# A change to a kernel

A Trainium2 kernel in raw Bass. Each change is traced through the code before it is run; then its result is given, and at the end why.

## The inputs

From the reference program:

~~~python
D_MODEL = 1024
BATCH = 1
SEQ = 256
DEPTH = 2
CHUNK = 64
N_MIXERS = 2
N_LAYERS_A = (DEPTH + 1) // 2
N_LAYERS_B = DEPTH // 2
SGU_BLOCK = 128
SGU_WIDTH = 2 * D_MODEL
SGU_GROUPS = 16
SGU_GROUP_DIM = SGU_WIDTH // SGU_GROUPS
RWKV_HEAD_DIM = 64
RWKV_HEADS = D_MODEL // RWKV_HEAD_DIM
DECAY_LORA = 64
AAA_LORA = 64
MV_LORA = 32
GATE_LORA = 128
FFN_HIDDEN = 4 * D_MODEL
RMS_EPS = 1e-6
LN_EPS = 1e-5
GN_EPS = 64e-5
DEPTH_2 = 1
ATTN_HEADS = 8
HEAD_DIM = 64
ATTN_WIDTH = ATTN_HEADS * HEAD_DIM
Q_BLOCK = 128
POOL_WINDOWS = (2, 4, 8, 16)
POOL_GROUPS = len(POOL_WINDOWS)
POOL_WIDTH = D_MODEL - ATTN_WIDTH
POOL_GROUP_DIM = POOL_WIDTH // POOL_GROUPS
IN_WIDTH = 3 * ATTN_WIDTH + ATTN_HEADS + POOL_WIDTH
N_EXPERT_GROUPS = 4
EXPERTS_PER_GROUP = 8
TOP_K_EXPERT = 2
D_EXPERT = 256
N_MOD = 6
EPS = 1e-6
NEG_INF = -1e30
FGATE_BIAS_INIT = 3.0
_drawn_inputs = setup_inputs
def setup_inputs(seed=0):
    out = dict(first_inputs(seed))
    for name, value in second_inputs(seed + 1).items():
        if name != "x":
            out[name + "_2"] = value
    return out
def setup_inputs(seed=0):
    import zlib
    import numpy as np
    out = dict(_drawn_inputs(seed))
    spreads = {}
    factors = {'sgu_b_in': 4.034,
     'sgu_ln_g': 3.485,
     'sgu_ln_b': 6.029,
     'rwkv_w_lora_a': 8.0,
     'rwkv_w_lora_b': 8.0,
     'rwkv_a0': 3.892,
     'rwkv_k_k': 4.035,
     'rwkv_k_a': 3.482,
     'rwkv_ln_g': 4.721,
     'rwkv_ln_b': 7.67,
     'norm_mix_g_2': 8.0,
     'norm_ffn_g_2': 4.723,
     'norm_final_g_2': 8.534,
     'b_fgate_2': 37.508,
     'pool_scale_2': 2.828,
     'b_router_group_2': 8.0,
     'b_router_expert_2': 8.0}
    for name, (base, spread) in spreads.items():
        noise = np.random.default_rng([zlib.crc32(name.encode()), seed]).standard_normal(out[name].shape)
        drawn = base * np.exp(spread * noise) if base else spread * noise
        out[name] = __import__('jax').numpy.asarray(drawn.astype(out[name].dtype))
    for name, factor in factors.items():
        out[name] = (out[name] * factor).astype(out[name].dtype)
    return out
~~~

## The kernel

This version passes the check below. Parts that the changes do not touch are left out, as marked.

~~~python
from contextlib import ExitStack
import numpy as np
import concourse.bass as bass
from concourse import mybir
F32 = mybir.dt.float32
F32R = mybir.dt.float32r
ALU = mybir.AluOpType
ACT = mybir.ActivationFunctionType
AX = mybir.AxisListType
P = 128
SEQ, D = 256, 1024
TT = SEQ // P
KT = D // P
# ... lines 14 to 18 left out
NCH = SEQ // CH
AH = 8
AW = AH * HD
PG = 4
WINDOWS = (2, 4, 8, 16)
NORMS = [0, 1, 2, 3, 4, "f", 5, "g"]
NG, NE = 4, 8
EXPERTS = NG * NE
DE = 256
NMOD = 6
CAP = 32
# ... lines 30 to 35 stand in the diff
RING = 4
AHEAD = 3
SLOT = 2048
STAGES = [("sgu_v", 8), ("sgu_u", 8), ("sgu_out", 8), ("ffn0", 32), ("rwkv_k", 4), ("rwkv_r", 4),
          ("rwkv_v", 4), ("rwkv_o", 4), ("ffn1", 32), ("in2", 8), ("out2", 4)]
FIRST, PIECES = {}, 0
for _name, _count in STAGES:
    FIRST[_name] = PIECES
    PIECES += _count
COLS = [("norm_mix0", 8), ("norm_mix1", 8), ("norm_ffn0", 8), ("norm_ffn1", 8), ("b_in_u", 16),
        ("sgu_ln_g", 16), ("sgu_ln_b", 16), ("mu", 48), ("w0", 8), ("a0", 8), ("k_k", 8),
# ... lines 47 to 51 left out
CONSTS = [("ident", 128), ("ones", 128), ("strict_lower", 64), ("strict_upper", 64),
# ... lines 53 to 59 left out
def shape_constants():
# ... lines 61 to 63 left out
    put("ident", np.eye(P))
# ... lines 65 to 78 left out
    half = np.arange(P)[:, None] // HD
# ... lines 80 to 93 left out
def attention_constants():
# ... lines 95 to 100 left out
    for odd in range(2):
        base = ODD * odd
        rows[base + AH:base + 2 * AH, 0] = 1.0
        rows[base:base + AH, 1] = 1.0
        for j in range(AH // 2):
            h = 2 * j + odd
# ... lines 107 to 116 left out
def build(nc, a, out):
    with ExitStack() as ctx:
        sems = {}
        def sem(name):
            if name not in sems:
                sems[name] = ctx.enter_context(nc.semaphore(name))
            return sems[name]
# ... lines 124 to 133 left out
        X = sb("X", TT * D)
# ... lines 135 to 145 left out
        Xv = X[:, :].rearrange("p (t d) -> p t d", t=TT)
# ... lines 147 to 157 left out
        ident = cc("ident")
# ... lines 159 to 235 left out
        gates = slot(10).rearrange("p (m d) -> p m d", m=2)
# ... lines 237 to 260 left out
        moe_index = nc.alloc_sbuf_tensor_at("moe_index", [P, EXTRA + 1], mybir.dt.int32, offset=where[0])
        where[0] += 64
        assert where[0] <= nc.sbuf_usable_end, where[0]
        iota = small[:, 384:640]
        slots12 = scr[:, 0:4].rearrange("p (w t) -> p w t", w=2)
        wslot = scr[:, 128:132].rearrange("p (b n) -> p b n", b=2)
        G12 = slot(8)[:, 0:4 * OCT].rearrange("p (w t n) -> p w t n", w=2, t=TT)
        Gw = [slot(8)[:, (4 + 2 * b) * OCT:(6 + 2 * b) * OCT] for b in range(2)]
        token_weight = [arena[:, 11 * SLOT + 204 + 2 * w:11 * SLOT + 206 + 2 * w] for w in range(2)]
        Grs = [slot_r(f"Gr{b}", 9, TT * OCT, TT * OCT * b) for b in range(2)]
        GrT = [tiles(g[:, :], TT) for g in Grs]
        scatter = [slot_r(f"scatter{b}", 9, TT * OCT, TT * OCT * (b + 2)) for b in range(2)]
        picked = [tiles(slot(4 + b)) for b in range(2)]
        e_silu = slot(6)[:, 0:DE].rearrange("p (k f) -> p k f", k=2)
        e_hid = slot(6)[:, DE:2 * DE].rearrange("p (k f) -> p k f", k=2)
        e_hidT = slot(6)[:, 2 * DE:3 * DE].rearrange("p (k s) -> p k s", k=2)
# ... lines 277 to 285 left out
        w_e = [[sb(f"w_e{b}{j}", SLOT, at=ring_at + 4 * SLOT * (3 * b + j)) for j in range(3)] for b in range(4)]
        gate_ahead = [[w_e[0][0][:, :], slot(7)], [w_e[1][0][:, :], slot(1)]]
        Yh, Yl = slot_r("Yh", 0, D), slot_r("Yl", 0, D, D)
# ... lines 289 to 294 left out
        ps = ctx.enter_context(nc.psum_tensor("ps", [P, 8, 512], F32))
# ... lines 296 to 301 left out
        def part(b):
# ... lines 303 to 324 left out
        def _(sp):
# ... lines 326 to 332 left out
            sp.dma_start(ident, a["consts"][:, CST["ident"]:CST["ident"] + P]).then_inc(sem("ident_in"), 16)
# ... lines 334 to 399 left out
            def gate_part_ahead(b, step, v):
                sp.dma_start(gate_ahead[b][step % 2].rearrange("p (o n) -> p o n", o=1),
                             w_expert[0][:, bass.ds(v, 1), :]).then_inc(sem(f"w_ahead{step % 2}"), 16)
            def four_loads(step, v, after_next=None):
                sp.wait_ge(sem("expert_gate_mm"), step)
# ... lines 405 to 412 left out
                sp.wait_ge(sem("gate_up_mm"), step)
                for b in range(FOUR):
                    expert_part(1, b, v[b])
                sp.wait_ge(sem("down_mm"), 2 * step)
# ... lines 417 to 433 left out
            last = EXPERTS // FOUR - 1
# ... lines 435 to 437 left out
            sp.wait_ge(sem("moe_index"), 1)
            more = sp.value_load(moe_index[0:1, EXTRA:EXTRA + 1], min_val=0, max_val=EXTRA)
# ... lines 440 to 450 left out
        def _(pool):
            def lo(n, i=None):
                pool.wait_ge(hi_done, n + 1 if i is None else i * RING + (n + 1))
                pool.tensor_tensor(wlo[n % RING][:, :], raw[n % RING][:, :],
                                   whi[n % RING][:, :].bitcast(F32), ALU.subtract).then_inc(lo_done, 1)
# ... lines 456 to 484 left out
        def _(act):
            def hi(n, i=0, per=0):
# ... lines 487 to 496 left out
                act.activation(whi[n % RING][:, :], raw[n % RING][:, :], ACT.Copy).then_inc(hi_done, 1)
# ... lines 498 to 563 left out
            def ffn(layer, n):
# ... lines 565 to 591 left out
                if layer == 1:
# ... lines 593 to 596 left out
                    for odd in range(2):
                        act.activation(wf_part(0, odd), w_f, ACT.Copy).then_inc(sem("c_sigmoid"), 1)
# ... lines 599 to 602 left out
                act.activation(one_less[:, 0:24], mu[:, 24:48], ACT.Copy, scale=-1.0, bias=1.0).then_inc(sem("lora_mid"), 1)
# ... lines 604 to 615 left out
            def rwkv():
# ... lines 617 to 631 left out
                act.activation(r_mid[64:128, :], ps[64:128, 2, 0:SEQ], ACT.Copy).then_inc(sem("lora_mid"), 1)
# ... lines 633 to 652 left out
                def r_copies(c):
                    act.wait_ge(used, MIX + 4 + c + 1)
                    act.activation(r_r[:, 2 * c:2 * c + 2, :], ps[:, 4 + c, :].rearrange("p (f n) -> p f n", f=2),
                                   ACT.Copy).then_inc(sem("rwkv_copied"), 1)
# ... lines 657 to 706 left out
                for q in range(4):
                    act.activation(r_ktm[:, q // 2, by_heads(q), :], turned(4 + q).rearrange("p (h s) -> p h s", h=8),
                                   ACT.Copy).then_inc(sem("turned"), 1)
                for q in range(4):
                    act.activation(r_AU[:, q // 2, by_heads(q), 0, :], turned(8 + q).rearrange("p (h s) -> p h s", h=8),
                                   ACT.Copy).then_inc(sem("turned"), 1)
                for q in range(4):
                    act.activation(r_gT[:, 2 * q:2 * q + 2, :], turned(12 + q).rearrange("p (f n) -> p f n", f=2), ACT.Copy
# ... lines 715 to 720 left out
                for q in range(4):
                    act.activation(r_AU[:, q // 2, by_heads(q), 1, :], turned(20 + q).rearrange("p (h s) -> p h s", h=8),
                                   ACT.Copy).then_inc(sem("turned"), 1)
                for b in range(8):
                    t, q = b // 4, b % 4
                    act.wait_ge(sem("PS_mm"), b + 1)
                    act.activation(r_PS[:, t, 4 * q:4 * q + 4, :, :],
                                   ps[:, (b + 4) % 8, :].rearrange("p (h w s) -> p h w s", h=4, w=2), ACT.Copy
# ... lines 729 to 740 left out
                for q in range(4):
                    act.wait_ge(sem("y_gated"), q + 1)
                    act.activation(ChT[:, 2 * q:2 * q + 2, :], ps[:, 4 + q, :].rearrange("p (f n) -> p f n", f=2), ACT.Copy
# ... lines 744 to 747 left out
            def gates_and_mixer():
                act.wait_ge(sem("ada_used"), 27)
                act.dma_start(gates[:, 0, :], a["b_ada_2"][:, 2 * D:3 * D].to_broadcast([P, D])
                              ).then_inc(sem("gate_in"), 16)
                act.dma_start(gates[:, 1, :], a["b_ada_2"][:, 5 * D:6 * D].to_broadcast([P, D])
# ... lines 753 to 781 left out
                for c in range(4):
                    act.wait_ge(used, IN + c + 1)
                    act.activation((qT if c < 2 else kT)[:, 2 * (c % 2):2 * (c % 2) + 2, :],
                                   ps[:, 4 + c, :].rearrange("p (f n) -> p f n", f=2), ACT.Copy,
# ... lines 786 to 794 left out
                def exponentials(p):
                    for h in (2 * p, 2 * p + 1):
                        act.wait_ge(sem("att_max"), h + 1)
                        for t, at in ((0, slice(0, P)), (1, slice(P, 3 * P))):
# ... lines 799 to 802 left out
                def token_copies(dst, first):
                    for t in range(TT):
                        act.activation(dst[:, t, :], ps[:, first + t, :], ACT.Copy).then_inc(sem("in2_copied"), 1)
                def pool_high(g):
                    act.wait_ge(sem("pmix_mm"), g + 1)
                    act.activation(C2hT[:, 4 + g, :], ps[:, 6 + g % 2, SEQ:2 * SEQ], ACT.Copy, scale=colv("pool_scale", g)
# ... lines 809 to 826 left out
                for j in range(2):
                    act.wait_ge(sem("att_tp"), j + 1)
                    act.activation(C2h[:, 512 * j:512 * (j + 1)], ps[:, 6 + j, :], ACT.Copy).then_inc(sem("c2_hi"), 1)
            def moe():
                act.dma_start(iota, a["iota"]).then_inc(sem("iota_in"), 16)
# ... lines 832 to 834 left out
                for t in range(TT):
                    act.activation(XhT[:, t, :], x_normal[:, t, :], ACT.Copy).then_inc(sem("x_hi"), 1)
                act.dma_start(finrow, a["norm_final_g_2"].unsqueeze(0).to_broadcast([P, D])
                              ).then_inc(sem("fin_in"), 16)
                act.wait_ge(sem("ro_logits"), 1)
                act.activation(ro[:, 72:80], ro[:, 72:80], ACT.Exp).then_inc(sem("ro_exp"), 1)
                act.wait_ge(sem("ro_logits"), 2)
                act.activation(ro[:, 200:202], ro[:, 200:202], ACT.Exp).then_inc(sem("ro_exp"), 1)
                def copy_picked(buf, part, bank):
                    for f in range(2):
                        k = 2 * part + f
                        ins = act.activation(picked[buf][:, k, :], ps[:, bank, OCT * f:OCT * (f + 1)],
                                             ACT.Identity, scale=gain2[:, 8 + k:9 + k], bias=modcol[:, 24 + k:25 + k])
                    ins.then_inc(sem("picked"), 1)
# ... lines 849 to 876 stand in the diff
            ffn(1, FIRST["ffn1"])
            gates_and_mixer()
            moe()
        @block.vector
        def _(dve):
            chained = [0]
            chain = sem("dve_chain")
            def do(ins):
                chained[0] += 1
                ins.then_inc(chain, 1)
            def settle():
                dve.wait_ge(chain, chained[0])
            def scales(m):
                for t in range(TT):
# ... lines 891 to 896 left out
                    else:
                        dve.tensor_scalar(tiles(diag[:, :], TT)[:, t, :], ident, rstd[:, t:t + 1], None, ALU.mult
                                          ).then_inc(sem("norm_xn"), 1)
            def lows(m, gain):
                for j in range(KT):
                    dve.wait_ge(sem("norm_hi"), 4 * m + j // 2 + 1)
                    dve.scalar_tensor_tensor(HlT[:, j, :], ps[:, 4 + j // 2, 256 * (j % 2):256 * (j % 2 + 1)], gain(j),
                                             HhT[:, j, :].bitcast(F32), ALU.mult, ALU.subtract
                                             ).then_inc(sem("norm_h"), 1)
            def add_to_x(name, parts, last):
                before = ACC_BEFORE[name] + (21 if name in ("ffn0", "ffn1") else 0)
                for b in parts:
                    if b < 3:
                        dve.wait_ge(acc_done, before + b + 1)
                    else:
                        dve.wait_ge(used, last)
                    dve.tensor_tensor(part(b), ps[:, b, :], part(b), ALU.add).then_inc(x_part, 1)
# ... lines 914 to 918 left out
            dve.tensor_tensor(wlo[0][:, :], raw[0][:, :], whi[0][:, :].bitcast(F32), ALU.subtract).then_inc(lo_done, 1)
# ... lines 920 to 952 left out
            for t in range(TT):
                dve.tensor_scalar(v[:, t, :], v[:, t, :], bna[:, 2 * t:2 * t + 1], rstd[:, t:t + 1],
                                  ALU.subtract, ALU.mult).then_inc(sem("v_norm"), 1)
# ... lines 956 to 969 left out
            def gate_low(q):
                at = slice(512 * (q % 2), 512 * (q % 2) + 512)
                dve.wait_ge(sem("gate_hi"), q + 1)
                dve.tensor_tensor(Al[:, at], ps[:, 4 + q % 4, :], Ah[:, at].bitcast(F32), ALU.subtract
# ... lines 974 to 980 left out
            def ffn(layer):
# ... lines 982 to 984 left out
                def squared(i, j):
# ... lines 986 to 990 left out
                    dve.tensor_tensor(Fl[:, 512 * j:512 * (j + 1)], hidden, Fh[:, 512 * j:512 * (j + 1)].bitcast(F32),
                                      ALU.subtract).then_inc(sem("ffn_hid"), 1)
# ... lines 993 to 997 left out
                def low(n):
                    dve.wait_ge(hi_done, n + 1)
                    dve.tensor_tensor(wlo[n % RING][:, :], raw[n % RING][:, :], whi[n % RING][:, :].bitcast(F32), ALU.subtract
                                      ).then_inc(lo_vector, 1)
                def ada(r, j):
                    unit = 3 * r + j
                    at, k = unit // KT, unit % KT
                    section, buf = macc[:, SLOT * at:SLOT * (at + 1)], slot(8 + j)
                    dve.wait_ge(sem(f"ada_in{j}"), 16 * r + 16)
                    if k == 0:
                        ins = dve.tensor_scalar(section, buf, cact[:, k:k + 1], None, ALU.mult)
                    else:
                        dve.wait_ge(sem("ada_used"), unit + 3)
                        ins = dve.scalar_tensor_tensor(section, buf, cact[:, k:k + 1], section, ALU.mult, ALU.add)
# ... lines 1012 to 1025 left out
                if layer == 1:
# ... lines 1027 to 1034 left out
                    for odd in range(2):
                        dve.wait_ge(sem("c_sigmoid"), 2 + odd)
# ... lines 1037 to 1048 left out
            def rwkv():
# ... lines 1050 to 1087 left out
                dve.tensor_tensor(slot(5), slot(6), slot(5), ALU.subtract).then_inc(sem("cum_excl"), 1)
# ... lines 1089 to 1173 left out
                def beside(lv, i):
# ... lines 1175 to 1184 left out
                    if lv == 3:
# ... lines 1186 to 1188 left out
                        dve.tensor_tensor(v, v, per_eight(mean, i), ALU.subtract).then_inc(sem("v_parts"), 1)
# ... lines 1190 to 1239 left out
                for pair in ((0, 1), (2, 3)):
                    for b in pair:
                        dve.wait_ge(sem("y_sq"), b + 1)
                        dve.tensor_reduce(var[:, 8 * b:8 * (b + 1)], eight(r_sq, b), AX.X, ALU.add).then_inc(sem("gn_var"), 1)
# ... lines 1244 to 1259 left out
                def low(q):
                    dve.wait_ge(sem("y_hi"), q + 1)
                    dve.tensor_tensor(ClT[:, 2 * q:2 * q + 2, :], ps[:, 4 + q, :].rearrange("p (f n) -> p f n", f=2),
                                      ChT[:, 2 * q:2 * q + 2, :].bitcast(F32), ALU.subtract).then_inc(sem("rwkv_T"), 1)
# ... lines 1264 to 1288 left out
            def gated_add(before, last):
                tmp = tiles(slot(4), 4)
                for b in range(4):
                    if b < 3:
                        dve.wait_ge(acc_done, before + b + 1)
                    else:
                        dve.wait_ge(used, last)
# ... lines 1296 to 1298 left out
                    dve.tensor_tensor(part(b), part(b), tmp[:, b, :], ALU.add).then_inc(x_part, 1)
            def mixer2():
# ... lines 1301 to 1400 left out
                for j in range(2):
                    dve.wait_ge(sem("c2_hi"), 4 + j + 1)
                    dve.tensor_tensor(C2l[:, 512 * j:512 * (j + 1)], ps[:, 6 + j, :], C2h[:, 512 * j:512 * (j + 1)].bitcast(F32),
                                      ALU.subtract).then_inc(sem("c2_lo"), 1)
                settle()
                gated_add(ACC_BEFORE["out2"], PIECES)
            def moe():
# ... lines 1408 to 1416 left out
                prod = ro[:, 256:256 + TT * EXPERTS].rearrange("p (t g e) -> p t g e", t=TT, g=NG)
                comb = ro[:, 384:384 + TT * EXPERTS].rearrange("p (t g e) -> p t g e", t=TT, g=NG)
# ... lines 1419 to 1423 left out
                def first_max(dst, src, top_value, n):
                    desc = cc("descending", 8 - n, n).unsqueeze(1).to_broadcast([P, TT, n])
                    step(dst, src, spread(top_value, n), ALU.is_equal)
                    step(dst, dst, desc, ALU.mult)
                    do(dve.tensor_reduce(rank, dst, AX.X, ALU.max))
                    settle()
                    step(dst, dst, spread(rank, n), ALU.is_equal)
# ... lines 1431 to 1433 left out
                do(dve.tensor_reduce(gmax, lg, AX.X, ALU.max))
                settle()
                dve.tensor_tensor(gexp, lg, spread(gmax, NG), ALU.subtract).then_inc(sem("ro_logits"), 1)
                first_max(gone, lg, gmax, NG)
                step(prod, le, gone.unsqueeze(3).to_broadcast([P, TT, NG, NE]), ALU.mult)
                do(dve.tensor_reduce(sel, prod.rearrange("p t g e -> p t e g"), AX.X, ALU.add))
                settle()
                do(dve.tensor_reduce(m1, sel, AX.X, ALU.max))
# ... lines 1442 to 1445 left out
                do(dve.tensor_reduce(m2, work, AX.X, ALU.max))
                settle()
                dve.tensor_tensor(e2, m2, m1, ALU.subtract).then_inc(sem("ro_logits"), 1)
# ... lines 1449 to 1453 left out
                over, limit = ro[:, 576:800].rearrange("p (n e) -> p n e", e=EXPERTS), ro[:, 960:967]
                table = ro[:, 256:256 + EXTRA * EXPERTS].rearrange("p (o e) -> p o e", e=EXPERTS)
                index = ro[:, 968:968 + EXTRA]
# ... lines 1457 to 1463 left out
                do(dve.tensor_scalar(base, iota[:, 0:EXPERTS], float(CAP), None, ALU.mult))
                do(dve.tensor_scalar(limit, iota[:, 1:8], float(CAP), None, ALU.mult))
                for t in range(TT):
                    dve.wait_ge(sem("x_hi"), t + 1)
                    do(dve.tensor_tensor(XlT[:, t, :], x_normal[:, t, :], XhT[:, t, :].bitcast(F32), ALU.subtract))
# ... lines 1469 to 1473 left out
                do(dve.tensor_scalar(beyond, at_slot, float(CAP), None, ALU.is_gt))
                do(dve.tensor_tensor(over, count.unsqueeze(1).to_broadcast([P, 7, EXPERTS]),
                                     limit.unsqueeze(2).to_broadcast([P, 7, EXPERTS]), ALU.is_gt))
                settle()
                do(dve.tensor_reduce(extra, over.rearrange("p n e -> p e n"), AX.X, ALU.add))
                settle()
                do(dve.tensor_tensor_scan(upto, cc("ones", 0, EXPERTS), extra, 0.0, ALU.mult, ALU.add))
                settle()
                do(dve.tensor_tensor(first, upto, extra, ALU.subtract))
                settle()
                do(dve.tensor_scalar(first, first, float(CAP), float(EXPERTS * CAP - CAP), ALU.mult, ALU.add))
                settle()
                do(dve.tensor_tensor(first, first, base, ALU.subtract))
                settle()
                def per_token(ap):
                    return ap.unsqueeze(1).to_broadcast([P, TT, EXPERTS])
# ... lines 1490 to 1494 left out
                for n, dst in enumerate((sel1, sel2)):
                    do(dve.tensor_reduce(slots12[:, n, :], dst, AX.X, ALU.add))
                settle()
                do(dve.tensor_scalar(slots12, slots12, 1.0, None, ALU.subtract))
                settle()
                for t in range(TT):
                    do(dve.tensor_scalar(G12[:, 1, t, :], iota, slots12[:, 1, t:t + 1], None, ALU.is_equal))
                settle()
                for t in range(TT):
                    ins = dve.scalar_tensor_tensor(GrT[0][:, t, :], iota, slots12[:, 0, t:t + 1], G12[:, 1, t, :],
                                                   ALU.is_equal, ALU.add)
                    if t < TT - 1:
                        do(ins)
                ins.then_inc(sem("one_hot"), 1)
                dve.wait_ge(sem("ro_exp"), 1)
                do(dve.tensor_reduce(top, gexp, AX.X, ALU.add))
# ... lines 1511 to 1520 left out
                dve.wait_ge(sem("one_hot"), 1)
                for n in range(2):
                    for t in range(TT):
                        do(dve.tensor_scalar(G12[:, n, t, :], iota, slots12[:, n, t:t + 1], token_weight[n][:, t:t + 1],
                                             ALU.is_equal, ALU.mult))
                settle()
                do(dve.tensor_tensor(Gw[0], G12[:, 0].rearrange("p t n -> p (t n)"),
                                     G12[:, 1].rearrange("p t n -> p (t n)"), ALU.add))
                settle()
                do(dve.tensor_scalar(slots12, slots12, float(OCT), None, ALU.subtract))
                do(dve.tensor_copy(Yh[:, :], zeros_bf[:, 0:1].to_broadcast([P, D])))
                do(dve.tensor_copy(scatter[1][:, :], zeros_bf[:, 0:1].to_broadcast([P, TT * OCT])))
                dve.tensor_copy(Yl[:, :], zeros_bf[:, 0:1].to_broadcast([P, D])).then_inc(sem("Y_lo"), 1)
                do(dve.tensor_tensor(table, upto.unsqueeze(1).to_broadcast([P, EXTRA, EXPERTS]),
                                     iota[:, 0:EXTRA].unsqueeze(2).to_broadcast([P, EXTRA, EXPERTS]), ALU.is_le))
                settle()
                do(dve.tensor_reduce(index, table, AX.X, ALU.add))
                settle()
                do(dve.tensor_scalar(index, index, float(EXPERTS - 1), None, ALU.min))
# ... lines 1540 to 1593 stand in the diff
                dve.wait_ge(sem("fin_in"), 32)
                for t in range(TT):
                    dve.wait_ge(sem("norm_std"), TT * nth("g") + t - 1)
                    do(dve.reciprocal(rstd[:, t:t + 1], std[:, t:t + 1]))
                    settle()
                    dve.scalar_tensor_tensor(Xv[:, t, :], Xv[:, t, :], rstd[:, t:t + 1], finrow, ALU.mult, ALU.mult
                                             ).then_inc(sem("out_ready"), 1)
            def transposed_split(name, dh, dl):
                for q in range(4):
                    dve.wait_ge(sem(f"{name}_tp"), q + 1)
                    both = slice(2 * q, 2 * q + 2)
# ... lines 1605 to 1607 left out
                    dve.tensor_tensor(dl[:, both, :], src, dh[:, both, :].bitcast(F32),
                                      ALU.subtract).then_inc(sem(f"{name}_T"), 1)
# ... lines 1610 to 1615 left out
        def _(pe):
# ... lines 1617 to 1626 left out
            def feature_tiles(n, bank, xh, xl, wait_k=None):
                wh, wl = piece(whi, n, KT), piece(wlo, n, KT)
                for f in range(2):
                    for k in range(KT):
                        if wait_k and f == 0:
                            wait_k(k)
                        c = slice(P * f, P * (f + 1))
# ... lines 1634 to 1636 left out
            def first_tiles(n, bank, xh, xl, wait_k=None, free=None):
                wh, wl = piece(whi, n, KT), piece(wlo, n, KT)
                for k in range(KT):
# ... lines 1640 to 1643 left out
                    for f in range(2):
                        c = slice(P * f, P * (f + 1))
# ... lines 1646 to 1650 left out
            def token_tiles(n, bank, xh, xl, half, wait_k=None, ts=range(TT)):
                wh, wl = piece(whi, n, 4), piece(wlo, n, 4)
                for t in ts:
                    for k in range(4):
                        if wait_k and t == 0:
                            wait_k(4 * half + k)
                        c = slice(P * t, P * (t + 1))
# ... lines 1658 to 1660 left out
            def accumulate(n, xh, xl, first, last, mark=False, ts=range(TT)):
                wh, wl = piece(whi, n, 2), piece(wlo, n, 2)
                for t in ts:
                    for half in range(2):
                        for k in range(2):
                            c = slice(P * t, P * (t + 1))
                            w = slice(512 * half, 512 * (half + 1))
                            ins = mm3(ps[:, 2 * t + half, :], xh[:, k, c], xl[:, k, c], wh[:, k, w], wl[:, k, w],
                                      first and k == 0, last and k == 1)
# ... lines 1670 to 1676 left out
            def norm(m):
                x = {4: scaled_x, 5: x_normal}.get(m, Xv)
                def turned(t, j):
                    return pe.matmul(ps[:, 4 + j // 2, 256 * (j % 2) + P * t:256 * (j % 2) + P * (t + 1)],
                                     x[:, t, P * j:P * (j + 1)], ident if m == 5 else tiles(diag[:, :], TT)[:, t, :],
# ... lines 1682 to 1727 left out
            for q in range(8):
                n = have(FIRST["sgu_out"] + q)
                pe.wait_ge(sem("gate_y"), q + 1)
                at = slice(512 * (q % 2), 512 * (q % 2) + 512)
# ... lines 1732 to 2079 left out
            def mixer2():
# ... lines 2081 to 2113 left out
                def prob_transposes(p):
                    pe.wait_ge(sem("att_exp"), 2 * p + 2)
                    for h in (2 * p, 2 * p + 1):
                        for b in range(3):
                            ins = pe.transpose(ps[:, 2 * (p % 2) + h % 2, P * b:P * (b + 1)], prob(h)[:, P * b:P * (b + 1)],
                                               ident)
# ... lines 2120 to 2141 left out
                def out_transposes():
                    for t in range(TT):
# ... lines 2144 to 2146 left out
                        for j in range(4):
                            ins = pe.transpose(ps[:, 6 + j // 2, SEQ * (j % 2) + P * t:SEQ * (j % 2) + P * (t + 1)],
                                               att_out[:, t, P * j:P * (j + 1)], ident)
# ... lines 2150 to 2207 left out
            def moe():
# ... lines 2209 to 2220 left out
                for t in range(TT):
                    for s_ in range(TT):
                        pe.matmul(ps[:, 7, EXPERTS * t:EXPERTS * (t + 1)], cum[:, s_, P * t:P * (t + 1)],
                                  chosen[:, s_, :], start=s_ == 0, stop=s_ == TT - 1)
                for s_ in range(TT):
                    ins = pe.matmul(ps[:, 7, 64:64 + EXPERTS], cc("ones"), chosen[:, s_, :],
# ... lines 2227 to 2230 left out
                def gather(buf, part, bank):
                    for f in range(2):
                        k = 2 * part + f
                        n = 0
                        for x in (XhT, XlT):
                            for t in range(TT):
                                ins = pe.matmul(ps[:, bank, OCT * f:OCT * (f + 1)], x[:, t, P * k:P * (k + 1)],
                                                GrT[buf][:, t, :], start=n == 0, stop=n == 3)
                                n += 1
                    ins.then_inc(sem("gather_mm"), 1)
                def scatter_transposes(buf, bank):
                    for pair in range(2):
                        for t in range(TT):
                            ins = pe.transpose(ps[:, bank, SEQ * pair + P * t:SEQ * pair + P * (t + 1)],
                                               tiles(Gw[buf], TT)[:, t, P * pair:P * (pair + 1)], ident)
                    ins.then_inc(sem("scatter_tp"), 1)
                def scatter_add(buf, pair, finish=False):
                    for t in range(TT):
                        w = scatter[buf][:, SEQ * pair + P * t:SEQ * pair + P * (t + 1)]
                        for half in range(2):
                            h = slice(512 * half, 512 * (half + 1))
                            pe.matmul(ps[:, 2 * t + half, :], w, Yh[:, h], start=False, stop=False,
                                      skip_group_check=True)
                            ins = pe.matmul(ps[:, 2 * t + half, :], w, Yl[:, h], start=False, stop=finish,
                                            skip_group_check=True)
                            if finish:
                                ins.then_inc(sem("moe_done"), 1)
# ... lines 2258 to 2319 stand in the diff
            ffn(0, FIRST["ffn0"])
            rwkv()
            ffn(1, FIRST["ffn1"])
            mixer2()
            moe()
def kernel(**inputs):
    import concourse.bacc as bacc
    from concourse.bass_utils import run_bass_kernel_spmd
    def columns(v):
        return np.asarray(v, np.float32).reshape(-1, P).T
# ... lines 2330 to 2332 left out
    parts = {"norm_mix0": g["norm_mix_g"][0], "norm_mix1": g["norm_mix_g"][1],
# ... lines 2334 to 2340 left out
    placed = {name: columns(v) for name, v in parts.items()}
    placed["norm_ffn2"] = interleaved(parts["norm_ffn2"])
    b_ada = parts["b_ada"].reshape(NMOD, D)
# ... lines 2344 to 2346 left out
    arrays["iota"] = np.ascontiguousarray(np.broadcast_to(np.arange(OCT, dtype=np.float32), (P, OCT)))
# ... lines 2348 to 2366 left out
~~~

## The check

Each version is built for the chip and then run in the instruction-level simulator with its race detector on. The run must end, and the outputs must be finite and agree with the reference within bounds. A version can fail by a data race, a semaphore race, a deadlock, NaN or inf, wrong values, a read of memory that it has not written, or a refusal by the build. The simulator fills memory that was never written with NaN and refuses most reads of bytes that still belong to an earlier tile. The race detector takes semaphore waits and drains, with what follows from them, as order. Queue order serves between TensorE's matmuls and transposes, except in the row-tile case below; on another engine it does not order a compute instruction's write after an earlier compute instruction's read, whatever the distance. It also counts as data races, when nothing orders them, two engines on one PSUM bank and 32-partition quadrant, reads included; two matmuls from different row tiles of one tiling mode into one bank and quadrant; and two Pool instructions in which different Q7 cores both read or both write the same 16 partitions, the cores being counted from each operand's start partition. A wait on an engine's compute instruction covers its earlier compute instructions. Most reads of SBUF or PSUM bytes last written under another tensor's name are refused, padding included.

## Change 1, to the kernel above

~~~diff
--- before.py
+++ after.py
@@ -30,6 +30,7 @@
 FOUR = 4
 OCT = 8 * CAP
 EXTRA = 16
+OCTS, EXTRA_OCTS = EXPERTS // 8, EXTRA // 8
 EPS, LN_EPS, GN_EPS = 1e-6, 1e-5, 64e-5
 KAPPA = float(np.exp(-0.5))
 NEG = -1e30
@@ -849,28 +850,31 @@
                 for part in range(4):
                     act.wait_ge(sem("gather_mm"), part + 1)
                     copy_picked(0, part, (6, 4, 5, 7)[part])
-                def two_octs(i):
-                    for q in range(2):
-                        for pr in range(2):
-                            m = 2 * q + pr
-                            act.wait_ge(sem("gate_up_mm"), i * 4 + (m + 1))
-                            act.activation(e_silu, ps[:, 6, 0:DE].rearrange("p (f k) -> p k f", k=2), ACT.Silu
-                                           ).then_inc(sem("e_silu"), 1)
-                            for odd in range(2):
-                                act.wait_ge(sem("gather_mm"), i * 8 + (4 * q + 2 * pr + 5 + odd))
-                                copy_picked(1 - q, 2 * pr + odd, 7)
-                            act.wait_ge(sem("scatter_copied"), i * 2 + (q + 1))
-                            for half in range(2):
-                                act.wait_ge(sem("Y_scaled"), i * 8 + (2 * m + half + 1))
-                                act.activation(Yh[:, 512 * half:512 * (half + 1)], ps[:, 4 + half, :], ACT.Copy
-                                               ).then_inc(sem("Y_hi"), 1)
-                act.wait_ge(sem("moe_index"), 1)
-                more = act.value_load(moe_index[0:1, EXTRA:EXTRA + 1], min_val=0, max_val=EXTRA)
-                with act.Fori(0, EXPERTS // 16) as i:
-                    two_octs(i)
+                def next_picked(o, parts):
+                    for part in parts:
+                        act.wait_ge(sem("gather_mm"), 4 * (o + 1) + part + 1)
+                        copy_picked(1 - o % 2, part, 7)
+                def oct(o, last):
+                    for pr in range(2):
+                        m = 2 * o + pr
+                        if not last:
+                            next_picked(o, (2 * pr, 2 * pr + 1))
+                        act.wait_ge(sem("gate_up_mm"), m + 1)
+                        act.activation(e_silu, ps[:, 6, 0:DE].rearrange("p (f k) -> p k f", k=2), ACT.Silu
+                                       ).then_inc(sem("e_silu"), 1)
+                        for half in range(2):
+                            act.wait_ge(sem("Y_scaled"), 2 * m + half + 1)
+                            act.activation(Yh[:, 512 * half:512 * (half + 1)], ps[:, 4 + half, :], ACT.Copy
+                                           ).then_inc(sem("Y_hi"), 1)
+                for o in range(OCTS):
+                    if o == OCTS - 1:
+                        act.wait_ge(sem("moe_index"), 1)
+                        more = act.value_load(moe_index[0:1, EXTRA:EXTRA + 1], min_val=0, max_val=EXTRA)
+                    oct(o, o == OCTS - 1)
                 with act.If(more > 0):
-                    with act.Fori(EXPERTS // 16, (EXPERTS + EXTRA) // 16) as i:
-                        two_octs(i)
+                    next_picked(OCTS - 1, range(4))
+                    for o in range(OCTS, OCTS + EXTRA_OCTS):
+                        oct(o, o == OCTS + EXTRA_OCTS - 1)
                 act.activation(scr[:, 100:101], eps, ACT.Sqrt)
                 squares("g", 6)
             rwkv()
@@ -1540,54 +1544,57 @@
                 settle()
                 do(dve.tensor_copy(moe_index[:, 0:EXTRA], index))
                 dve.tensor_copy(moe_index[:, EXTRA:EXTRA + 1], upto[:, EXPERTS - 1:EXPERTS]).then_inc(sem("moe_index"), 1)
-                def two_octs(i):
-                    for q in range(2):
-                        for pr in range(2):
-                            m = 2 * q + pr
-                            if pr == 0:
-                                for w in range(2):
-                                    for t in range(TT):
-                                        ins = dve.tensor_scalar(G12[:, w, t, :], iota, slots12[:, w, t:t + 1],
-                                                                token_weight[w][:, t:t + 1], ALU.is_equal, ALU.mult)
-                                ins.then_inc(sem("next_slots"), 1)
-                                dve.wait_ge(sem("next_slots"), i * 6 + (3 * q + 1))
-                                dve.tensor_scalar(slots12, slots12, float(OCT), None, ALU.subtract
-                                                  ).then_inc(sem("next_slots"), 1)
-                                dve.tensor_tensor(Gw[1 - q], G12[:, 0].rearrange("p t n -> p (t n)"),
-                                                  G12[:, 1].rearrange("p t n -> p (t n)"), ALU.add
-                                                  ).then_inc(sem("next_slots"), 1)
-                                dve.wait_ge(sem("next_slots"), i * 6 + (3 * q + 3))
-                                dve.tensor_scalar(Grs[1 - q][:, :], Gw[1 - q], 0.0, None, ALU.is_gt
-                                                  ).then_inc(sem("one_hot"), 1)
-                            dve.wait_ge(sem("e_silu"), i * 4 + (m + 1))
-                            dve.tensor_tensor(e_hid, ps[:, 6, DE:2 * DE].rearrange("p (f k) -> p k f", k=2), e_silu,
-                                              ALU.mult).then_inc(sem("e_hid"), 1)
-                            if pr == 0:
-                                dve.wait_ge(sem("scatter_tp"), i * 2 + (q + 1))
-                                dve.tensor_scalar(scatter[q][:, :], ps[:, 7, :], 0.0, None, ALU.is_gt)
-                                dve.tensor_reduce(wslot[:, q, :], ps[:, 7, :].rearrange("p (b n) -> p b n", b=2), AX.X,
-                                                  ALU.add).then_inc(sem("scatter_copied"), 1)
-                            dve.wait_ge(sem("hidT_mm"), i * 4 + (m + 1))
-                            dve.tensor_copy(e_hidT, ps[:, 6, 0:DE].rearrange("p (k s) -> p k s", k=2)
-                                            ).then_inc(sem("e_hidT"), 1)
-                            for half in range(2):
-                                h = slice(512 * half, 512 * (half + 1))
-                                dve.wait_ge(sem("down_mm"), i * 8 + (2 * m + half + 1))
-                                dve.scalar_tensor_tensor(ps[:, 4 + half, :], ps[:, 4 + half, :], wslot[:, q, pr:pr + 1],
-                                                         gates[:, 1, h], ALU.mult, ALU.mult).then_inc(sem("Y_scaled"), 1)
-                            for half in range(2):
-                                h = slice(512 * half, 512 * (half + 1))
-                                dve.wait_ge(sem("Y_hi"), i * 8 + (2 * m + half + 1))
-                                ins = dve.tensor_tensor(Yl[:, h], ps[:, 4 + half, :], Yh[:, h].bitcast(F32), ALU.subtract)
-                            ins.then_inc(sem("Y_lo"), 1)
-                settle()
-                dve.wait_ge(sem("moe_index"), 1)
-                more = dve.value_load(moe_index[0:1, EXTRA:EXTRA + 1], min_val=0, max_val=EXTRA)
-                with dve.Fori(0, EXPERTS // 16) as i:
-                    two_octs(i)
+                def next_one_hot(o):
+                    buf = 1 - o % 2
+                    for w in range(2):
+                        for t in range(TT):
+                            ins = dve.tensor_scalar(G12[:, w, t, :], iota, slots12[:, w, t:t + 1],
+                                                    token_weight[w][:, t:t + 1], ALU.is_equal, ALU.mult)
+                    ins.then_inc(sem("next_slots"), 1)
+                    dve.wait_ge(sem("next_slots"), 3 * o + 1)
+                    dve.tensor_scalar(slots12, slots12, float(OCT), None, ALU.subtract).then_inc(sem("next_slots"), 1)
+                    dve.tensor_tensor(Gw[buf], G12[:, 0].rearrange("p t n -> p (t n)"),
+                                      G12[:, 1].rearrange("p t n -> p (t n)"), ALU.add).then_inc(sem("next_slots"), 1)
+                    dve.wait_ge(sem("next_slots"), 3 * o + 3)
+                    dve.tensor_scalar(Grs[buf][:, :], Gw[buf], 0.0, None, ALU.is_gt).then_inc(sem("one_hot"), 1)
+                def oct(o, last):
+                    q = o % 2
+                    if not last:
+                        next_one_hot(o)
+                    for pr in range(2):
+                        m = 2 * o + pr
+                        if pr == 0:
+                            dve.wait_ge(sem("scatter_tp"), o + 1)
+                            dve.tensor_scalar(scatter[q][:, :], ps[:, 7, :], 0.0, None, ALU.is_gt)
+                            dve.tensor_reduce(wslot[:, q, :], ps[:, 7, :].rearrange("p (b n) -> p b n", b=2), AX.X,
+                                              ALU.add).then_inc(sem("scatter_copied"), 1)
+                        dve.wait_ge(sem("e_silu"), m + 1)
+                        dve.tensor_tensor(e_hid, ps[:, 6, DE:2 * DE].rearrange("p (f k) -> p k f", k=2), e_silu,
+                                          ALU.mult).then_inc(sem("e_hid"), 1)
+                        dve.wait_ge(sem("hidT_mm"), m + 1)
+                        dve.tensor_copy(e_hidT, ps[:, 6, 0:DE].rearrange("p (k s) -> p k s", k=2)
+                                        ).then_inc(sem("e_hidT"), 1)
+                        dve.wait_ge(sem("scatter_copied"), o + 1)
+                        for half in range(2):
+                            h = slice(512 * half, 512 * (half + 1))
+                            dve.wait_ge(sem("down_mm"), 2 * m + half + 1)
+                            dve.scalar_tensor_tensor(ps[:, 4 + half, :], ps[:, 4 + half, :], wslot[:, q, pr:pr + 1],
+                                                     gates[:, 1, h], ALU.mult, ALU.mult).then_inc(sem("Y_scaled"), 1)
+                        for half in range(2):
+                            h = slice(512 * half, 512 * (half + 1))
+                            dve.wait_ge(sem("Y_hi"), 2 * m + half + 1)
+                            ins = dve.tensor_tensor(Yl[:, h], ps[:, 4 + half, :], Yh[:, h].bitcast(F32), ALU.subtract)
+                        ins.then_inc(sem("Y_lo"), 1)
+                settle()
+                for o in range(OCTS):
+                    if o == OCTS - 1:
+                        dve.wait_ge(sem("moe_index"), 1)
+                        more = dve.value_load(moe_index[0:1, EXTRA:EXTRA + 1], min_val=0, max_val=EXTRA)
+                    oct(o, o == OCTS - 1)
                 with dve.If(more > 0):
-                    with dve.Fori(EXPERTS // 16, (EXPERTS + EXTRA) // 16) as i:
-                        two_octs(i)
+                    next_one_hot(OCTS - 1)
+                    for o in range(OCTS, OCTS + EXTRA_OCTS):
+                        oct(o, o == OCTS + EXTRA_OCTS - 1)
                 for b in range(4):
                     dve.wait_ge(sem("moe_done"), b + 1)
                     dve.tensor_tensor(part(b), ps[:, b, :], part(b), ALU.add).then_inc(x_part, 1)
@@ -2258,62 +2265,70 @@
                 pe.wait_ge(sem("one_hot"), 1)
                 for part in range(4):
                     gather(0, part, (6, 4, 5, 7)[part])
-                def two_octs(i):
-                    for q in range(2):
-                        for pr in range(2):
-                            m = 2 * q + pr
-                            for j in range(2):
-                                if j == 0:
-                                    pe.wait_ge(sem(f"w_ahead{m % 2}"), i * 64 + 32 * (m // 2 + 1))
-                                    pe.wait_ge(sem("w_in0"), i * 128 + 32 * (m + 1))
-                                else:
-                                    pe.wait_ge(sem("w_in1"), i * 256 + 64 * (m + 1))
-                                for k in range(KT):
-                                    if pr == 0 and j == 0 and k % 2 == 0:
-                                        pe.wait_ge(sem("picked"), i * 8 + (4 * q + k // 2 + 1))
-                                    for b in range(FOUR):
-                                        w = gate_ahead[b][m % 2] if j == 0 and b < 2 else w_e[b][j][:, :]
-                                        w = w.rearrange("p (k n) -> p k n", k=KT)
-                                        at = P * pr + CAP * b
-                                        ins = pe.matmul(ps[CAP * b:CAP * (b + 1), 6, DE * j:DE * (j + 1)],
-                                                        picked[q][:, k, at:at + CAP], w[:, k, :],
-                                                        start=k == 0, stop=k == KT - 1)
-                                ins.then_inc(sem("gate_up_mm" if j else "expert_gate_mm"), 1)
-                            pe.wait_ge(sem("Y_lo"), i * 4 + (m + 1))
-                            if pr == 0:
-                                scatter_transposes(q, 7)
-                            else:
-                                pe.wait_ge(sem("scatter_copied"), i * 2 + (q + 1))
-                            scatter_add(1 - q if pr == 0 else q, 1 - pr)
-                            pe.wait_ge(sem("e_hid"), i * 4 + (m + 1))
+                def next_gather(o, parts):
+                    for part in parts:
+                        if part == 0:
+                            pe.wait_ge(sem("one_hot"), o + 2)
+                            pe.wait_ge(sem("scatter_copied"), o + 1)
+                        else:
+                            pe.wait_ge(sem("picked"), 4 * (o + 1) + part)
+                        gather(1 - o % 2, part, 7)
+                def projections(o, pr, j):
+                    m = 2 * o + pr
+                    if j == 0:
+                        pe.wait_ge(sem(f"w_ahead{m % 2}"), 32 * (m // 2 + 1))
+                        pe.wait_ge(sem("w_in0"), 32 * (m + 1))
+                    else:
+                        pe.wait_ge(sem("w_in1"), 64 * (m + 1))
+                    for k in range(KT):
+                        if pr == 0 and j == 0 and k % 2 == 0:
+                            pe.wait_ge(sem("picked"), 4 * o + k // 2 + 1)
+                        for b in range(FOUR):
+                            w = gate_ahead[b][m % 2] if j == 0 and b < 2 else w_e[b][j][:, :]
+                            w = w.rearrange("p (k n) -> p k n", k=KT)
+                            at = P * pr + CAP * b
+                            ins = pe.matmul(ps[CAP * b:CAP * (b + 1), 6, DE * j:DE * (j + 1)],
+                                            picked[o % 2][:, k, at:at + CAP], w[:, k, :],
+                                            start=k == 0, stop=k == KT - 1)
+                    ins.then_inc(sem("gate_up_mm" if j else "expert_gate_mm"), 1)
+                def oct(o, last):
+                    q = o % 2
+                    for pr in range(2):
+                        m = 2 * o + pr
+                        projections(o, pr, 0)
+                        pe.wait_ge(sem("Y_lo"), m + 1)
+                        if pr == 0:
+                            scatter_transposes(q, 7)
+                        else:
+                            pe.wait_ge(sem("scatter_copied"), o + 1)
+                        scatter_add(1 - q if pr == 0 else q, 1 - pr)
+                        if not last:
+                            next_gather(o, (2 * pr, 2 * pr + 1))
+                        projections(o, pr, 1)
+                        pe.wait_ge(sem("e_hid"), m + 1)
+                        for k in range(2):
+                            ins = pe.transpose(ps[:, 6, P * k:P * (k + 1)], e_hid[:, k, :], ident)
+                        ins.then_inc(sem("hidT_mm"), 1)
+                        pe.wait_ge(sem("e_hidT"), m + 1)
+                        pe.wait_ge(sem("w_in2"), 64 * (m + 1))
+                        for half in range(2):
                             for k in range(2):
-                                ins = pe.transpose(ps[:, 6, P * k:P * (k + 1)], e_hid[:, k, :], ident)
-                            ins.then_inc(sem("hidT_mm"), 1)
-                            if pr == 0:
-                                pe.wait_ge(sem("one_hot"), i * 2 + (q + 2))
-                                pe.wait_ge(sem("scatter_copied"), i * 2 + (q + 1))
-                            else:
-                                pe.wait_ge(sem("picked"), i * 8 + (4 * q + 6))
-                            gather(1 - q, 2 * pr, 7)
-                            pe.wait_ge(sem("picked"), i * 8 + (4 * q + 2 * pr + 5))
-                            gather(1 - q, 2 * pr + 1, 7)
-                            pe.wait_ge(sem("e_hidT"), i * 4 + (m + 1))
-                            pe.wait_ge(sem("w_in2"), i * 256 + 64 * (m + 1))
-                            for half in range(2):
-                                for k in range(2):
-                                    for b in range(FOUR):
-                                        w = w_e[b][2][:, :].rearrange("p (k n) -> p k n", k=2)
-                                        ins = pe.matmul(ps[CAP * b:CAP * (b + 1), 4 + half, :],
-                                                        e_hidT[:, k, CAP * b:CAP * (b + 1)],
-                                                        w[:, k, 512 * half:512 * (half + 1)], start=k == 0, stop=k == 1)
-                                ins.then_inc(sem("down_mm"), 1)
-                pe.wait_ge(sem("moe_index"), 1)
-                more = pe.value_load(moe_index[0:1, EXTRA:EXTRA + 1], min_val=0, max_val=EXTRA)
-                with pe.Fori(0, EXPERTS // 16) as i:
-                    two_octs(i)
+                                for b in range(FOUR):
+                                    w = w_e[b][2][:, :].rearrange("p (k n) -> p k n", k=2)
+                                    ins = pe.matmul(ps[CAP * b:CAP * (b + 1), 4 + half, :],
+                                                    e_hidT[:, k, CAP * b:CAP * (b + 1)],
+                                                    w[:, k, 512 * half:512 * (half + 1)], start=k == 0, stop=k == 1)
+                            ins.then_inc(sem("down_mm"), 1)
+                for o in range(OCTS):
+                    if o == OCTS - 1:
+                        pe.wait_ge(sem("moe_index"), 1)
+                        more = pe.value_load(moe_index[0:1, EXTRA:EXTRA + 1], min_val=0, max_val=EXTRA)
+                    oct(o, o == OCTS - 1)
                 with pe.If(more > 0):
-                    with pe.Fori(EXPERTS // 16, (EXPERTS + EXTRA) // 16) as i:
-                        two_octs(i)
+                    pe.wait_ge(sem("Y_lo"), EXPERTS // FOUR + 1)
+                    next_gather(OCTS - 1, range(4))
+                    for o in range(OCTS, OCTS + EXTRA_OCTS):
+                        oct(o, o == OCTS + EXTRA_OCTS - 1)
                     pe.wait_ge(sem("Y_lo"), (EXPERTS + EXTRA) // FOUR + 1)
                 pe.wait_ge(sem("Y_lo"), EXPERTS // FOUR + 1)
                 scatter_add(1, 1, True)
~~~

### Trace

1. Hunks in order.
   - Constants: OCTS=4, EXTRA_OCTS=2.
   - ScalarE: `two_octs` loops become an unrolled `oct(o, last)`. `next_picked` moves ahead of the SiLU, the `scatter_copied` wait goes, and `value_load` moves to o=3.
   - VectorE: `next_one_hot` is split out. The bank 7 copies move before the `e_silu` wait, and a `scatter_copied` wait is added before scaling.
   - TensorE: gathers into bank 7 move between scatter_add and the up projection. The last oct of each run skips its gathers, and the If body starts with a `Y_lo` wait and four gathers.

2. Names and scope. EXPERTS=32 and EXTRA=16 are defined before the new line. `for part in parts` is local to its helper, so `part(b)` in the VectorE code still reaches the outer function. `more` is assigned at o=3, before the If uses it. No new buffer appears, so there is no space question.

3. Do the absolute counts match the old ones, since the printed SP loads keep theirs?
   - With m=4i+m', old `i * 64 + 32 * (m // 2 + 1)` equals `32 * (m // 2 + 1)`. `w_in0` 32(m+1) and `w_in1`/`w_in2` 64(m+1) agree in the same way.
   - TensorE still signals expert_gate, gate_up and down in the order 1, 1, 2 per step, for 8 steps and then 4 more. SP's `sem("down_mm"), 2 * step` sees the same sequence.

4. One-hot counts. The initial build gives one_hot=1, and o=0,1,2 give 2,3,4. Oct 3 skips; in the If, `next_one_hot(3)` gives 5 and o=4 gives 6. The gather's wait is o+2: 2,3,4, then 5 and 6. `next_slots` before call o is 3o, also for o=3 after the skip, so `3 * o + 1` and `3 * o + 3` name the intended increments.

5. picked and gather_mm. Four initial parts, then octs 0..2 give 16. The skipped oct 3 adds none; `next_picked(3, range(4))` waits for 17..20 and oct 4 for 21..24. Oct 4's projections wait for `4 * o + k // 2 + 1` = 17..20, and oct 5's for 21..24. All are reached.

6. Bank 7, where TensorE, ScalarE and VectorE meet.
   - Oct 0: the initial part 3 is copied as picked 4. `projections(0,0,0)` waits for that at k=6 before `scatter_transposes(q, 7)`.
   - VectorE waits `scatter_tp` 1, reads twice, and the reduce raises `scatter_copied` to 1. Gather part 0 waits for it. Part 1 waits picked 5, part 2 picked 6, part 3 picked 7.
   - Oct 1's transposes follow picked 8.
   - Oct 3 makes no gathers, so part 0 in the If needs only `scatter_copied` 4, which it waits for. The two readers are separated by gather_mm, so the dropped ScalarE wait leaves no hole: the gather that ScalarE waits on followed `scatter_copied`.

7. Bank 6. The gate half is written, then gathers run in bank 7, then the up half is written. Could ScalarE read bank 6 in between? Its SiLU waits `gate_up_mm` m+1. VectorE's product waits `e_silu` m+1, transposes wait `e_hid`, VectorE's copy waits `hidT_mm`, and the next gate projection follows TensorE's `e_hidT` wait. The up half's start flag clears bits only after the gate group is complete; the Trainium skill's PSUM page says data is kept. The gate sums survive.

8. Banks 4 and 5. At m=0 the initial gathers there were copied (picked 2, 3 waited). Each later down projection follows `Y_lo` m+1, after VectorE's last read. ScalarE reads half 0 after Y_scaled 2m+1 while VectorE scales half 1 in another bank. VectorE subtracts after Y_hi.

9. scatter and wslot are written earlier now, before `e_silu`. Is the old scatter[q] still being read?
   - At oct o its last reader is `scatter_add(1 - q, 1)` in oct o-1's successor sense; counting directly, scatter[0] from oct 0 is read in oct 0 pr 1 and oct 1 pr 0. It is rewritten in oct 2 after `scatter_tp` 3, which TensorE issues after both. A wait on an engine's compute instruction covers its earlier compute instructions.
   - scatter[1], zeroed at first, is read at m=0 and rewritten only in oct 1.
   - wslot[:, q] was read as a scalar two octs before. Those reads raised Y_scaled, ScalarE waited, and VectorE waited Y_hi. The new read follows `dve.wait_ge(sem("scatter_copied"), o + 1)`, so the stale pointer-scalar danger that the Trainium skill describes for VectorE is closed.

10. One-hot buffers are written at the oct's head.
    - Gw[1-q] was last read by scatter_transposes of oct o-1, which VectorE waited for through `scatter_tp` o. Grs[1-q] was read by gathers in oct o-2, behind later down_mm waits.
    - G12's reader, the Gw add, is covered by next_slots 3o+3. slots12 is rewritten after 3o+1 and next read after 3o+3.
    - The first trip follows `settle()`. In the If, Gw[0] was last read in oct 2 and Grs[0] in oct 1.
    - TensorE's read of Gw[0] in oct 0 follows Y_lo 1, later in VectorE order than the write; afterwards one_hot covers it.

11. picked and Y buffers. ScalarE writes picked[1-q] in oct o after a gather_mm issued behind oct o-1's up projection, its last reader. Yh and Yl are rewritten after down_mm m, which follows scatter_add at m. ScalarE's rewrite of Yh against VectorE's earlier read is ordered by TensorE's Y_lo wait. e_silu is rewritten after gate_up_mm m+1, behind TensorE's `e_hid` m wait.

12. Is there a cycle? In oct 0, VectorE builds one_hot 2 and waits scatter_tp. TensorE does gate, Y_lo 1 and transposes. VectorE copies, TensorE gathers parts 0 and 1 with ScalarE copying each, then up, SiLU, product, transposes, down, scale, Y_hi, Y_lo 2. At pr=1 TensorE gathers part 2, whose copy comes next in ScalarE's order after Y_hi. A middle oct repeats this. Oct 3 skips the same parts on all three engines.

13. Ends. Y_lo starts at 1 and is 9 after oct 3, so the If's wait for 9 is met. Oct 5 leaves 13 = 48/4+1. The final `scatter_add(1, 1, True)` needs scatter[1], and o=3 and o=5 are both odd. The moved `value_load` on each engine follows `moe_index` 1, raised before VectorE's oct 0. SP's and Pool's remaining lines are left out and unchanged.

14. Weighing. No count is off and no operand is new to its engine. The riskiest access is the earlier gather into bank 7 after VectorE's copy; `pe.wait_ge(sem("scatter_copied"), o + 1)` closes it, with the copy now ahead of VectorE's `e_silu` wait. The unseen SP waits leave a small remainder. The forecast is that this version should pass.

Verdict before the run: it passes the check (chance of passing: 88 in 100).

### Result

The version passed the check.

## Why change 1 passed

A near version deadlocked:

~~~text
DeadlockException: Deadlock detected!
simulate(): machine quiescent with 54 timeline(s) still parked — deadlock:
  core 0 I-10130: parked on SemWait { wait: SyncWait { sync_type: semaphore, id: 96, ant_name: Some("barrier_Pool_Activation_PE_DVE_SP_gather"), wait_mode: sem_ge_imm, wait_value: Some(4), wait_reg: None }, receive_overhead_ns: 8 }
  core 0 I-1914: parked on SemWait { wait: SyncWait { sync_type: semaphore, id: 126, ant_name: Some("gate_up_mm"), wait_mode: sem_ge_imm, wait_value: Some(1), wait_reg: None }, receive_overhead_ns: 8 }
[cut]
~~~

From that version to this one:

~~~diff
--- before.py
+++ after.py
@@ -858,9 +858,9 @@
                     for pr in range(2):
                         m = 2 * o + pr
+                        if not last:
+                            next_picked(o, (2 * pr, 2 * pr + 1))
                         act.wait_ge(sem("gate_up_mm"), m + 1)
                         act.activation(e_silu, ps[:, 6, 0:DE].rearrange("p (f k) -> p k f", k=2), ACT.Silu
                                        ).then_inc(sem("e_silu"), 1)
-                        if not last:
-                            next_picked(o, (2 * pr, 2 * pr + 1))
                         for half in range(2):
                             act.wait_ge(sem("Y_scaled"), 2 * m + half + 1)
~~~

The riskiest place is the handshake between TensorE and ScalarE over bank 7. TensorE now runs `next_gather(o, (2 * pr, 2 * pr + 1))` before `projections(o, pr, 1)`, the only source of `gate_up_mm`. In oct 0, part 1 waits `picked` 4·1+1 = 5, which ScalarE raises by copying part 0. ScalarE therefore has to make that copy before it waits for `gate_up_mm` 1. The placement of `next_picked(o, (2 * pr, 2 * pr + 1))` above `act.wait_ge(sem("gate_up_mm"), m + 1)` ensures it.

The near version has those lines the other way round. ScalarE waits `gate_up_mm` 1, TensorE waits `picked` 5 ahead of the up projection, and neither can move. The message shows I-1914 parked on `gate_up_mm` with value 1. It names no engine, so that this is ScalarE's wait, with TensorE on `picked` 5, is the likely reading from the code.

The rule comes from the code: each queue runs in order, so a consumer must serve waits in the order in which the producer needs them. In the kernel before the change, ScalarE did take SiLU first, but TensorE's gathers came after both projections and the `hidT_mm` transposes, so a step's `gate_up_mm` did not depend on the copies made in that same step.

On a chip. No chip run of this version is shown, and a pass in the simulator leaves that open.

The trace in hindsight. The forecast was right. Step 12 decided it: it runs oct 0 with "TensorE gathers parts 0 and 1 with ScalarE copying each, then up, SiLU", the very order that the near version breaks. Step 5 supplies the `picked` counts and step 6 the wait for `picked` 5. Step 3 and step 13 leaned on SP and Pool lines that are left out; the passing run settles that doubt for the path taken. Whether the check's inputs took the If body is not shown, so octs 4 and 5 rest on the recounted code.

To carry over. When work on a producing engine is moved ahead of the instruction that raises a semaphore, check that the partner engine serves that work before it waits on that semaphore, and run the first trip with real counts on both queues.
